# A change to a kernel

A Trainium2 kernel in raw Bass. Each change is traced through the code before it is run; then its result is given, and at the end why.

## The inputs

From the reference program:

~~~python
D_MODEL = 1024
BATCH = 1
SEQ = 512
DEPTH = 1
N_MIXERS = 2
RMS_EPS = 1e-6
DN_HEAD_DIM = 128
DN_HEADS = D_MODEL // DN_HEAD_DIM
DN_WIDTH = DN_HEADS * DN_HEAD_DIM
DN_CONV = 4
DN_CHUNK = 64
DN_IN = 4 * DN_WIDTH + 2 * DN_HEADS
SWA_HEAD_DIM = 64
SWA_HEADS = D_MODEL // SWA_HEAD_DIM
SWA_KV_HEADS = SWA_HEADS // 8
SWA_GROUP = SWA_HEADS // SWA_KV_HEADS
SWA_QKV = (SWA_HEADS + 2 * SWA_KV_HEADS) * SWA_HEAD_DIM
WINDOW = 128
SWA_BLOCK = WINDOW
NUM_BUCKETS = 32
MAX_DISTANCE = 128
D_FF = 4 * D_MODEL
N_DN_LAYERS = (DEPTH + N_MIXERS - 1) // N_MIXERS
N_SWA_LAYERS = DEPTH // N_MIXERS
NSA_HEADS = 8
NSA_KV_GROUPS = 2
NSA_HPG = NSA_HEADS // NSA_KV_GROUPS
NSA_HEAD_DIM = 64
NSA_WIDTH = NSA_HEADS * NSA_HEAD_DIM
NSA_KV_WIDTH = NSA_KV_GROUPS * NSA_HEAD_DIM
CMP_BLOCK = 32
CMP_STRIDE = 16
CMP_HIDDEN = 128
SLC_BLOCK = 64
SLC_TOPK = 16
WINDOW_2 = 512
N_BRANCH = 3
FORCED_SCORE = 1.0e4
MLA_HEADS = 8
MLA_NOPE_DIM = 64
MLA_ROPE_DIM = 32
MLA_V_DIM = 64
Q_BLOCK = 128
def setup_inputs(seed=0):
    out = dict(first_inputs(seed))
    for name, value in second_inputs(seed + 1).items():
        if name != "x":
            out[name + "_2"] = value
    return out
def setup_inputs(seed=0):
    import zlib
    import numpy as np
    out = dict(_drawn_inputs(seed))
    spreads = {}
    factors = {'norm_mix': 2.87,
     'norm_mlp': 3.322,
     'norm_final': 3.005,
     'dn_norm_w': 4.762,
     'ada_b_2': 8.0,
     'norm_g_2': 8.0,
     'cmp_pos_2': 8.0,
     'cmp_k_w1_2': 7.184,
     'cmp_k_w2_2': 6.742,
     'q_norm_g_2': 8.0,
     'w_q_up_2': 3.256,
     'kv_norm_g_2': 8.0,
     'final_norm_g_2': 2.818}
    for name, (base, spread) in spreads.items():
        noise = np.random.default_rng([zlib.crc32(name.encode()), seed]).standard_normal(out[name].shape)
        drawn = base * np.exp(spread * noise) if base else spread * noise
        out[name] = __import__('jax').numpy.asarray(drawn.astype(out[name].dtype))
    for name, factor in factors.items():
        out[name] = (out[name] * factor).astype(out[name].dtype)
    return out
~~~

## The kernel

This version passes the check below. Parts that the changes do not touch are left out, as marked.

~~~python
import itertools
from contextlib import ExitStack
import numpy as np
import concourse.bass as bass
from concourse import mybir
P = 128
D = 1024
T = 512
KT = D // P
CH = T // P
H = 8
FF = 4 * D
# ... lines 13 to 41 left out
N_NSA, N_STEPS = 64, 96
# ... lines 43 to 51 left out
def step_fill(i):
    if i < 2:
        return 6, 0
    return 4, 1 if Z_FIRST <= i < N_NSA and i % 4 else 2
def unit_hooks():
    hooks, made = {}, 0
    for i in range(Z_LAST):
        made += sum(step_fill(i))
# ... lines 60 to 68 left out
JOBS = {"rot ks": ("dve", "sin ks"), "turn vs": ("dve", "post vs"), "rot q0": ("dve", "sin q0"),
# ... lines 70 to 74 left out
        "block scores 1": ("dve", "scaled 1"), "latent sums": ("dve", "latent base"), "block turned 0": ("act", "ev block 0"),
        "block turned 1": ("act", "ev block 1"), "latent root 0": ("dve", "cq 1"), "latent root 1": ("dve", "ckv"),
# ... lines 77 to 142 left out
def build(nc, A, out, const_cols, const2_cols):
# ... lines 144 to 146 left out
    with ctx:
# ... lines 148 to 319 left out
        ps = ctx.enter_context(nc.psum_tensor("ps", [P, 8, T], F32))
# ... lines 321 to 325 left out
        for name in """ident_in const_in nm_in nm_tr nm_col ones_set ba_hi eps_set x_sq x_rms x_inv x_dg xtr xev rs_ps x_f h_hi h_lo vec_in vec_tr vec_col out_done w_hi w_lo w_used n_sq n_acc
# ... lines 327 to 334 left out
            e_sq e_add at_s at_mask at_max at_neg at_exp at_scale at_t at_tev at_lo at_o at_inv at_coef at_part at_done
# ... lines 336 to 342 left out
        STEPS = {
            "pe": ["mlp sums", "mlp across", "modulation", "positions turned", "square sums 2", "root 2 across",
                "rot ks", "turn vs", "rot q0", "turn gate", "rot kr", "rot kw", "turn vw", "square sums 1",
                "root 1 across", "rot q1", "swap k", "hidden k", "swap v", "hidden v", "rot q2", "second layer",
                "rotate kc", "rot q3", "block scores 0", "block scores 1", "latent sums", "block turned 0",
                "block turned 1", "latent root 0", "latent root 1", "block values 0", "block values 1",
# ... lines 349 to 370 left out
            "dve": ["mlp mean", "mlp inv", "mlp h 0", "mlp h 1", "mlp low 0", "mlp h 2", "mlp h 3", "mlp low 2",
# ... lines 372 to 376 left out
                "post kw", "post vw", "x base", "x normed 0", "x normed 1", "x normed 2", "sin q1", "post q1",
# ... lines 378 to 380 left out
                "sum inv", "coef", "probs", "latent base q", "latent base", "z 0", "cq 0", "cq 1", "ckv",
# ... lines 382 to 414 left out
        def after(eng, who, name):
            eng.wait_ge(s[who + "_steps"], step_count(who, name))
# ... lines 417 to 436 left out
        def step_key(i):
            if i < N_NSA:
                return "nsa", i // 16, i // 4 % 2, i // 8 % 2, i % 4
            return "mla", (i - N_NSA) // 4, None, None, i % 4
# ... lines 441 to 449 left out
        def combined(p):
            return (p + 1) // 4 if p < N_NSA // 2 else N_NSA // 8 + p - N_NSA // 2 + 1
# ... lines 452 to 496 left out
        def _(sp):
# ... lines 498 to 523 left out
            def decay_rows(use):
                if 2 <= use < H:
                    sp.wait_ge(s["clamped"], use - 1)
                elif use in (H, H + 1):
                    sp.wait_ge(s["clamped"], use - 1)
                elif use > H + 1:
# ... lines 530 to 550 left out
            for n in range(5, DN_UNITS + KT):
                if n < 8:
                    pass
                elif n < DN_UNITS:
# ... lines 555 to 614 left out
            def load_two(name):
# ... lines 616 to 622 left out
                elif name == "gk":
                    sp.dma_start(stage[:, slot, :, 0:MN], w_in2_T[:, :, AT_GATE:AT_GATE + MN]).then_inc(w_in[slot], 16)
                    sp.dma_start(stage[:, slot, :, MN:MD], w_in2_T[:, :, AT_KR:AT_KR + MR]).then_inc(w_in[slot], 16)
                elif name in ("oC", "oD"):
                    sp.dma_start(stage[:, slot, :, :].rearrange("p m c -> p (m c)"), w_out2_T[:, KH + 2 + (name == "oD"), :])\
                        .then_inc(w_in[slot], 16)
                elif name[0] == "o":
# ... lines 630 to 639 left out
            for name in UNITS2:
# ... lines 641 to 654 left out
                if name == "z6":
                    after(sp, "pe", "block turned 1")
# ... lines 657 to 672 left out
        def _(act):
# ... lines 674 to 801 left out
            def o_first(h, c):
# ... lines 803 to 805 left out
                elif h:
# ... lines 807 to 935 left out
            for m in range(KT):
                if m < KT - RING:
                    next_hi(U_MLP + (QUARTERS - 1) * 16 + KT + m, (U_MLP + m) % RING)
                elif m < KT - 1:
# ... lines 940 to 953 left out
            def taken(name):
# ... lines 955 to 959 left out
                elif name[0] == "c":
# ... lines 961 to 1019 left out
                kind, e, b, g, qt = step_key(i)
                keys, coef = (qt + 1) * P, ainv[:, i % 4:i % 4 + 1]
                act.wait_ge(s["at_inv"], i + 1)
                if kind == "nsa":
                    at = (g * 4 + e) * 3 + 1 + b
                    if i == 0:
                        after(act, "dve", "gates")
                    coef = acoef[:, i % 4:i % 4 + 1]
                    act.activation(coef, ainv[:, i % 4:i % 4 + 1], ACT.Copy, scale=gate2[:, qt, at:at + 1]).then_inc(s["at_coef"], 1)
                    act.wait_ge(s["at_coef"], i + 1)
                act.activation(prob[:, i % 2, 0:keys], prob[:, i % 2, 0:keys], ACT.Copy, scale=coef).then_inc(s["at_scale"], 1)
            def turned(i):
                act.wait_ge(s["at_t"], i + 1)
                if i >= 4:
                    act.wait_ge(s["at_o"], i // 2 - 1)
                act.activation(turned_tile(0, i), ps[:, 4, 0:(i % 4 + 1) * P], ACT.Copy).then_inc(s["at_tev"], 1)
            def block_tanh(w):
                name = f"hidden {'kv'[w]}"
                after(act, "pe", name)
                done(act.activation(hid[:, w, 0], aux_bank(name)[:, 0:2 * NCP].rearrange("p (g n) -> p g n", g=2),
                                    ACT.Tanh, scale=0.5), f"tanh {'kv'[w]}")
            def mix_high(k):
                after(act, "dve", f"mixed {k}")
                if k == 0:
                    act.wait_ge(s["w_used"], N2["z7"] + 1)
                done(act.activation(hhi[:, k], gated[:, k % 2], ACT.Copy), f"mix high {k}")
            def jobs(i):
                if i == 0:
                    value_high(1, "vw")
                if i == 2:
                    after(act, "pe", "root 1 across")
                    done(act.activation(rr1[:, :], aux_bank("root 1 across"), ACT.Copy), "ev root 1")
                if i in (12, 16):
                    block_tanh((12, 16).index(i))
                if i == 32:
                    after(act, "dve", "less max")
                    done(act.activation(csc[:, :, :], csc[:, :, :], ACT.Exp), "block exp")
                if i == 28:
                    after(act, "act", "ev cq1")
                    for w in range(2):
                        done(act.activation(csq[w][:, :], cn[:, w], ACT.Square), f"square cq{w}")
                if i == 32:
                    after(act, "act", "ev ckv")
                    done(act.activation(csq[2][:, :], cn[:, 2], ACT.Square), "square ckv")
                if i in (37, 38):
                    g = i - 37
                    after(act, "pe", f"block turned {g}")
                    done(act.activation(cpT[:, g], aux_bank(f"block turned {g}"), ACT.Copy), f"ev block {g}")
                if i in VALUE_STEP:
                    n = VALUE_STEP.index(i)
                    after(act, "pe", f"latent values {n}")
                    if n == 2:
                        after(act, "pool", "cos up 0")
                    if n == 4:
                        after(act, "dve", "mixed 3")
                    done(act.activation(v_mla[n // 4][:, n % 4, :, 0:DK], aux_bank(f"latent values {n}")[:, 0:4 * DK].rearrange("p (h d) -> p h d", h=4),
                                        ACT.Copy), f"latent values {n}")
                if i in ROPE_STEP:
                    g = ROPE_STEP.index(i)
                    after(act, "pe", f"q rope {g}")
                    if g:
                        after(act, "dve", "z 7")
                    done(act.activation(qraw[g][:, :], aux_bank(f"q rope {g}"), ACT.Copy), f"ev q rope {g}")
                for j in range(QH // 2):
                    for what, dst in enumerate((qm, km)):
                        if i == PAIR_STEP[j] + what:
                            name = f"{'qk'[what]} up {j}"
                            after(act, "pe", name)
                            if what and j < 2:
                                after(act, "pool", "key rows")
                            else:
                                act.wait_ge(s["at_s"], 32 * (j + 1) if j < 2 else N_NSA + 8 * (j - 1))
                            for r in range(2):
                                ins = act.activation(dst[group(r), 2 * j % 4 + r], aux_bank(name)[group(r)], ACT.Copy)
                            done(ins, f"ev {name}")
                if i in (70, 71):
                    for k in ((i - 70) * 2, (i - 70) * 2 + 1):
                        mix_high(k)
                if i in (76, 84, 92):
                    mix_high(4 + (76, 84, 92).index(i))
# ... lines 1100 to 1111 stand in the diff
                done(act.activation(hhi[:, KT - 1, tokens(x)], mixed(KT - 1)[:, tokens(x)], ACT.Copy), f"mix high {KT - 1} {x}")
            def squares(e, x):
                after(act, "pe", f"back {e} {x}")
                for c in (2 * x, 2 * x + 1):
                    if e:
                        after(act, "act", f"squares {e - 1} {c}")
                    done(act.activation(squared[:, c], ps[:, BACK_BANKS[e][x], c % 2 * BACK:(c % 2 + 1) * BACK],
                                        ACT.Square, accum_out=row_sums[:, c, e:e + 1]), f"squares {e} {c}")
            def out_root(x):
                after(act, "dve", f"row sums {x}")
                after(act, "act", "root table")
                done(act.activation(row_mean[:, 1, 2 * x:2 * x + 2], row_mean[:, 0, 2 * x:2 * x + 2], ACT.Sqrt,
                                    scale=1.0 / D, bias=K["eps"][:, 0:1]), f"out root {x}")
            def rows_scaled(c):
                after(act, "dve", f"out inv {c // 2}")
                done(act.activation(y[:, c, 0:D - BACK], y[:, c, 0:D - BACK], ACT.Copy, scale=row_mean[:, 2, c:c + 1]), f"y {c}")
            last_high(0)
            done(act.activation(row_mean[:, 3, 0:1], K["eps"][:, 0:1], ACT.Sqrt), "root table")
            last_high(1)
            for e in range(4):
                squares(e, 0)
            out_root(0)
            squares(0, 1)
            rows_scaled(0)
            squares(1, 1)
            rows_scaled(1)
            squares(2, 1)
            squares(3, 1)
            out_root(1)
            rows_scaled(2)
        @block.gpsimd
        def _(pool):
            def split_lo(n, slot, cols=P, ks=KT):
                pool.wait_ge(s["ba_hi"], 1) if known(n, 0) else pool.wait_ge(s["w_hi"], n)
                pool.tensor_tensor(wlo[:, slot, 0:ks, 0:cols], stage[:, slot, 0:ks, 0:cols], whi[:, slot, 0:ks, 0:cols],
                                   ALU.subtract).then_inc(s["w_lo"], 1)
            pool.memset(epsc[:, :], EPS).then_inc(s["eps_set"], 1)
            pool.memset(ones0[:, :], 1.0).then_inc(s["ones_set"], 1)
            for t in (lev32, lev64, inv, turned32, turned64):
                pool.memset(t[:, :, :], 0.0).then_inc(s["zeroed"], 1)
            pool.memset(invT[:, :, :, :], 0.0).then_inc(s["zeroed"], 1)
            pool.memset(blocks[:, :, :], 0.0).then_inc(s["zeroed"], 1)
            pool.memset(half_power[:, :], -0.5).then_inc(s["zeroed"], 1)
            pool.wait_ge(s["zeroed"], 8)
            pool.memset(blocks[:, :, :].rearrange("p r j -> p (r j)")[:, 0:BLK * BLK:BLK + 1], 1.0).then_inc(s["zeroed"], 1)
            pool.wait_ge(w_in[0], 16)
            pool.tensor_copy(whi[:, 0, :, 0:BA_N], stage[:, 0, :, 0:BA_N]).then_inc(s["ba_hi"], 1)
            split_lo(0, 0, BA_N)
            split_lo(1, 1)
            for n in range(2, 4):
                split_lo(n, n)
            def next_split(name):
                n = UNIT[name] + RING
                split_lo(n, n % RING)
            def clamp(h):
                pool.wait_ge(gcr_in[h % 2], h // 2 * 16 + 16)
                if h >= 2:
                    pool.wait_ge(s["low_ready"], h - 1)
                for c in range(CH):
                    ins = pool.tensor_scalar(dec[:, h % 2, c, :], gcrow[:, h % 2, c * P:(c + 1) * P], gcs[:, h, c:c + 1], 0.0,
                                             ALU.subtract, ALU.max)
                ins.then_inc(s["clamped"], 1)
            split_lo(RING, 0)
            for h in range(H):
                if h == 1:
                    clamp(0)
                if h:
                    clamp(h)
                next_split(f"k{h}")
            next_split("q0")
            next_split("v0")
            pool.wait_ge(s["k_norm"], 4 * H)
            pool.tensor_tensor(krs[:, :, :].rearrange("p h c -> p (h c)"), kss[:, :, :].rearrange("p h c -> p (h c)"),
                               half_power[:, :], ALU.pow).then_inc(s["k_root"], 1)
            for h in range(H - 2):
                next_split(f"z{h}")
            def out_low(h):
                pool.wait_ge(s["g_hi"], h + 1)
                pool.tensor_tensor(alo[0][:, h], gf[:, :], ahi[0][:, h], ALU.subtract).then_inc(s["g_lo"], 1)
            def out_power(h):
# ... lines 1192 to 1276 left out
            for i in range(N_STEPS):
                spine_units(i)
                if i == 1:
                    after(pool, "dve", "x base")
# ... lines 1281 to 1286 left out
                if i == 38:
                    after(pool, "dve", "latent base")
# ... lines 1289 to 1303 left out
        def _(dve):
# ... lines 1305 to 1667 left out
            for m in range(KT):
# ... lines 1669 to 1673 left out
                elif m < KT - 1:
# ... lines 1675 to 1702 left out
            after(dve, "pe", "positions turned")
# ... lines 1704 to 1811 left out
            def block_out(i, k):
                after(dve, "pe", f"block values {k}")
                dve.wait_ge(s["at_done"], combined((i - 5) // 2))
                done(dve.tensor_tensor(o_nsa[:, k, :], o_nsa[:, k, :], aux_bank(f"block values {k}"), ALU.add), f"block out {k}")
            def latent_base():
                after(dve, "pe", "latent sums")
                bank = aux_bank("latent sums")
                done(dve.tensor_scalar(lbase[:, 0:CH], bank[:, 0:CH], 4.0, EPS, ALU.mult, ALU.add), "latent base q")
                done(dve.tensor_scalar(lbase[:, CH:2 * CH], bank[:, CH:2 * CH], 8.0, EPS, ALU.mult, ALU.add), "latent base")
# ... lines 1821 to 1828 left out
            def mix(k):
                dve.wait_ge(s["at_done"], combined(N_NSA // 2 - 1 if k < 4 else N_NSA // 2 + 4 * (k - 3) - 1))
# ... lines 1831 to 1834 left out
            def out_sum(name):
# ... lines 1836 to 1840 left out
                elif name[1] != "A":
# ... lines 1842 to 1849 left out
            def most(i):
# ... lines 1851 to 1860 left out
                dve.tensor_scalar(aneg[:, c], amax[:, c], -(SCALE if i < N_NSA else SCALE_M), None, ALU.mult).then_inc(s["at_neg"], 1)
# ... lines 1862 to 1866 left out
            def turned_low(i):
                dve.wait_ge(s["at_tev"], i + 1)
                dve.tensor_tensor(turned_tile(1, i), ps[:, 4, 0:(i % 4 + 1) * P], turned_tile(0, i), ALU.subtract).then_inc(s["at_lo"], 1)
            def combine(p):
# ... lines 1871 to 1873 left out
                n, bank = combined(p), ps[:, 7, :] if kind == "nsa" else pair_cols(x)
# ... lines 1875 to 1879 left out
                    dve.tensor_tensor(head_rows(p), head_rows(p), bank[0:DK], ALU.add).then_inc(s["at_part"], 1)
                else:
                    dve.tensor_copy(head_rows(p), bank[0:DK]).then_inc(s["at_part"], 1)
                dve.wait_ge(s["at_part"], n)
                dve.tensor_tensor(head_rows(p), head_rows(p), bank[DK:2 * DK], ALU.add).then_inc(s["at_done"], 1)
            def latent_low(n):
                after(dve, "act", f"latent values {n}")
                v = v_mla[n // 4][:, n % 4]
                done(dve.tensor_tensor(v[:, :, DK:2 * DK], aux_bank(f"latent values {n}")[:, 0:4 * DK].rearrange("p (h d) -> p h d", h=4),
                                       v[:, :, 0:DK], ALU.subtract), f"latent low {n}")
            def jobs(i):
                if i == 1:
                    value_low(1, "vw")
                if i - 1 in VALUE_STEP:
                    latent_low(VALUE_STEP.index(i - 1))
                if 3 <= i < 11:
                    k = i - 3
                    after(dve, "act", "ev root 1")
                    done(dve.scalar_tensor_tensor(out=xT[:, k], in0=xT[:, k], scalar=V["norm_final"][:, k:k + 1],
                                                  in1=rr1[:, :], op0=ALU.mult, op1=ALU.mult), f"x normed {k}")
                if i in (5, 17, 21):
                    q = (5, 17, 21).index(i) + 1
                    rotated(f"q{q}", q2T[:, q], ("kw", "q1", "q2")[q - 1])
                if i in (9, 10, 13, 14):
                    window((i - 9) // 4, (i - 9) % 4)
                if i in (12, 16):
                    hidden((12, 16).index(i))
                if i == 19:
                    block_keys()
                if i == 20:
                    block_keys_rotated()
                if i == 1:
                    after(dve, "pe", "square sums 1")
                    done(dve.tensor_scalar(xbase[:, 0:CH], ps[:, 4, 0:CH], 1.0, EPS, ALU.mult, ALU.add), "x base")
                if i in (27, 31):
                    block_scaled((27, 31).index(i))
                if i == 32:
                    block_less_max()
                if i == 37:
                    latent_base()
                if i == 33:
                    block_sums()
                if i == 34:
                    after(dve, "dve", "seen")
                    block_probs()
                if i in (41, 42, 43, 44):
                    block_out(i, i - 41)
                if i == 39:
                    after(dve, "pe", "latent root 0")
                    for w in range(2):
                        done(dve.scalar_tensor_tensor(out=cn[:, w], in0=cn[:, w], scalar=V["q_norm_g_2"][:, w:w + 1],
                                                      in1=aux_bank("latent root 0"), op0=ALU.mult, op1=ALU.mult), f"cq {w}")
                if i == 40:
                    after(dve, "pe", "latent root 1")
                    done(dve.scalar_tensor_tensor(out=cn[:, 2], in0=cn[:, 2], scalar=V["kv_norm_g_2"],
                                                  in1=aux_bank("latent root 1"), op0=ALU.mult, op1=ALU.mult), "ckv")
                if i in HOOKS and HOOKS[i][0] == "z":
                    z_silu(int(HOOKS[i][1]))
                if i - 2 in ROPE_STEP:
                    g = ROPE_STEP.index(i - 2)
                    after(dve, "pe", f"rot up {g}")
                    done(dve.tensor_tensor(rsin[:, :], aux_bank(f"rot up {g}"), table[:, 2], ALU.mult), f"sin up {g}")
                if i in (57, 58, 59, 65, 77, 78, 79, 82):
                    h = (57, 58, 59, 65, 77, 78, 79, 82).index(i)
                    after(dve, "dve", f"sin up {h // 4}")
                    after(dve, "pool", f"cos up {h // 4}")
                    dve.wait_ge(s["at_s"], 16 * (h + 1) if h < 4 else N_NSA + 4 * (h - 3))
                    r = group(1 - h % 2)
                    done(dve.tensor_tensor(qm[r, h % 4], rcos[r, :], rsin[r, :], ALU.add), f"q ready {h}")
                if i in (69, 70):
                    for k in range((i - 69) * 2, (i - 69) * 2 + 2):
                        mix(k)
                if i in (75, 83, 91):
                    mix(4 + (75, 83, 91).index(i))
            def last_mix(x):
                dve.wait_ge(s["at_done"], combined(N_STEPS // 2 - 2 + x))
                if x == 0:
                    after(dve, "pool", f"mix low {KT - 3}")
                done(dve.scalar_tensor_tensor(out=mixed(KT - 1)[:, tokens(x)], in0=out_tile(KT - 1)[:, tokens(x)], scalar=0.5,
                                              in1=zs2[:, KT - 1, tokens(x)], op0=ALU.mult, op1=ALU.mult), f"mixed {KT - 1} {x}")
            def last_low(x):
                after(dve, "act", f"mix high {KT - 1} {x}")
                done(dve.tensor_tensor(hlo[:, KT - 1, tokens(x)], mixed(KT - 1)[:, tokens(x)], hhi[:, KT - 1, tokens(x)], ALU.subtract),
                     f"mix low {KT - 1} {x}")
# ... lines 1964 to 1973 stand in the diff
                    out_sum(f"oB{i - A_FIRST - 17}")
                if 5 <= i and i % 2:
                    combine((i - 5) // 2)
                if i == N_STEPS:
                    for m in range(4):
                        last_sum("C", m)
                if i == N_STEPS + 1:
                    last_sum("C", 4)
                    last_sum("C", 5)
                    last_mix(0)
                    last_sum("C", 6)
                    last_sum("C", 7)
                    last_low(0)
                jobs(i)
            combine(N_STEPS // 2 - 1)
            def half_sum(m, x):
                after(dve, "pe", f"oD{m} {x}")
                after(dve, "dve", f"sum oC{m}")
                done(dve.scalar_tensor_tensor(out=xT[:, m, tokens(x)], in0=last_bank(m)[:, tokens(x)],
                                              scalar=mod[:, 2 * KT + m:2 * KT + m + 1], in1=xT[:, m, tokens(x)],
                                              op0=ALU.mult, op1=ALU.add), f"sum oD{m} {x}")
            def raw_rows(e, x):
                after(dve, "act", f"squares {e} {2 * x + 1}")
                dve.wait_ge(s["grow_in"], 16)
                done(dve.tensor_tensor(y[:, 2 * x:2 * x + 2, e * BACK:(e + 1) * BACK],
                                       ps[:, BACK_BANKS[e][x], :].rearrange("p (c f) -> p c f", c=2),
                                       bc_mid(grow[:, e * BACK:(e + 1) * BACK], 2), ALU.mult), f"raw {e} {x}")
            def row_sum(x):
                after(dve, "act", f"squares 3 {2 * x + 1}")
                done(dve.tensor_reduce(row_mean[:, 0, 2 * x:2 * x + 2], row_sums[:, 2 * x:2 * x + 2, :], AX.X, ALU.add), f"row sums {x}")
            def out_inverse(x):
                after(dve, "act", f"out root {x}")
                done(dve.reciprocal(row_mean[:, 2, 2 * x:2 * x + 2], row_mean[:, 1, 2 * x:2 * x + 2]), f"out inv {x}")
                after(dve, "dve", f"out inv {x}")
            def last_rows(c):
                done(dve.scalar_tensor_tensor(out=y[:, c, D - BACK:], in0=ps[:, BACK_BANKS[3][c // 2], c % 2 * BACK:(c % 2 + 1) * BACK],
                                              scalar=row_mean[:, 2, c:c + 1], in1=grow[:, D - BACK:], op0=ALU.mult, op1=ALU.mult),
                     f"y last {c}")
            half_sum(0, 0)
            half_sum(1, 0)
            last_mix(1)
            half_sum(2, 0)
            last_low(1)
            half_sum(3, 0)
            for m in range(4, KT):
                half_sum(m, 0)
                if m % 2 == 0:
                    raw_rows((m - 4) // 2, 0)
            half_sum(0, 1)
            raw_rows(2, 0)
            half_sum(1, 1)
            row_sum(0)
            half_sum(2, 1)
            half_sum(3, 1)
            out_inverse(0)
            last_rows(0)
            half_sum(4, 1)
            raw_rows(0, 1)
            half_sum(5, 1)
            last_rows(1)
            half_sum(6, 1)
            raw_rows(1, 1)
            half_sum(7, 1)
            raw_rows(2, 1)
            row_sum(1)
            out_inverse(1)
            last_rows(2)
            last_rows(3)
            done(dve.tensor_scalar(y[:, 3, 0:D - BACK], y[:, 3, 0:D - BACK], row_mean[:, 2, 3:4], None, ALU.mult), "y 3")
        @block.tensor
        def _(pe):
            def unit_parts(n, slot, hi, lo, width=P, ready=None, ks=range(KT), bank=None):
                pe.wait_ge(s["w_lo"], n + 1)
                bank = ps[0:width, slot % 2, :] if bank is None else bank
                todo = [(k, w, x) for k in ks for w, x in ((whi, hi), (wlo, hi), (whi, lo))]
                for i, (k, w, x) in enumerate(todo):
                    if ready is not None and i % 3 == 0:
                        ready(k)
                    mm = pe.matmul(bank, w[:, slot, k - ks[0], 0:width], x[:, k], start=(i == 0), stop=(i == len(todo) - 1))
                    if i == len(todo) - 1:
# ... lines 2054 to 2127 left out
            def consumed(n):
# ... lines 2129 to 2131 left out
                elif name[0] == "z":
# ... lines 2133 to 2193 left out
            def fill(n):
                some(stream, n)
                filled[0] += n
            def fill_to(n):
                fill(max(0, n - filled[0]))
# ... lines 2199 to 2263 left out
            def v_new(h, c):
# ... lines 2265 to 2270 left out
                elif c:
# ... lines 2272 to 2299 left out
            fill(24)
            level_32a(0)
            fill(6)
            level_32b(0)
            k_rows(0)
            fill(6)
            level_64a(0)
            fill(6)
            level_64b(0)
            fill(6)
# ... lines 2310 to 2313 left out
            for h in range(H):
# ... lines 2315 to 2317 left out
                fill(F_A)
# ... lines 2319 to 2321 left out
                fill(F_A)
# ... lines 2323 to 2326 left out
                fill(3 if ahead else F_A)
# ... lines 2328 to 2330 left out
                fill(3)
                o_first(h, 1)
                state_sum(h, 1)
                fill(F_A)
                o_rows(h, 1)
                state_read(h, 2)
                fill(F_A)
                v_new(h, 2)
                fill(3)
# ... lines 2340 to 2343 left out
                fill(F_A)
# ... lines 2345 to 2348 left out
                fill(3 if ahead else F_A)
# ... lines 2350 to 2352 left out
                fill(3)
                o_first(h, 3)
                o_rows(h, 3)
                fill(F_A)
                if ahead:
                    qk_products(g)
                    q_sums(g)
                    fill(F_A)
                    v_rows(g)
                    fill_to(48 * (g + 1))
            fill(15)
            out_turn(H - 1)
            fill(4 * 3 * (H - 1))
# ... lines 2366 to 2392 left out
            def up_units(q):
# ... lines 2394 to 2402 left out
                for m in range(first, KT):
                    if m < 2:
                        pe.wait_ge(s["res"], q * KT + KT - 1 + m)
                    elif not first or m > 2:
# ... lines 2407 to 2438 left out
            done(pe.transpose(ps[:, 4, P:P + CMP_HALF], cpos[0:CMP_HALF, :], ident[0:CMP_HALF, 0:CMP_HALF]),
                 "positions turned")
# ... lines 2441 to 2527 left out
            def block_turned(g):
                job = f"block turned {g}"
# ... lines 2530 to 2635 left out
                                   ready=(lambda k: after(pe, "pool", f"mix low {k}")) if m == 0 else None)
                for m in tiles:
                    after(pe, *UNIT_READER[UNITS2[UNITS2.index(f"oB{m}") - 2]])
                    yield from two(f"oB{m}", ks=range(KH, KH + 2),
                                   ready=(lambda k: after(pe, "pool", f"mix low {k}")) if m == 0 else None)
            def last_products(part, m):
                n, x = N2[f"o{part}"], KH + 2 + "CD".index(part)
                after(pe, "dve", f"sum o{part}{m - 2}" if m >= 2 else f"sum o{'BC'['CD'.index(part)]}{KT - 2 + m}")
                if m == 0:
                    pe.wait_ge(s["w_lo"], n + 1)
                    after(pe, "act", f"mix high {x}")
                for j, (w, h) in enumerate(((whi, hhi), (wlo, hhi), (whi, hlo))):
                    if m == 0 and j == 2:
                        after(pe, "pool" if part == "C" else "dve", f"mix low {x}")
                    mm = pe.matmul(last_bank(m), w[:, n % RING, m], h[:, x], start=(j == 0), stop=(j == 2))
                    if j == 2:
                        done(mm, f"o{part}{m}")
                    yield
            def last_fillers():
                for m in tiles:
                    yield from last_products("C", m)
            stream = itertools.chain(fillers(), out_fillers(), last_fillers())
            def fill(i, n):
                if i < Z_LAST or A_FIRST <= i:
                    some2(n)
            def jobs(i):
                if i == 0:
                    turn("vw")
                    square_sums_1()
                if i == 2:
                    job_free(pe, "root 1 across")
                    after(pe, "pool", "inv 1")
                    done(across(aux_bank("root 1 across"), nrec[:, CH:2 * CH]), "root 1 across")
                if i in (5, 17, 21):
                    rotate(f"q{(5, 17, 21).index(i) + 1}")
                if i in (9, 13):
                    swap((9, 13).index(i))
                if i in (12, 16):
                    hidden((12, 16).index(i))
                if i == 19:
                    second_layer()
                if i == 20:
                    rotate_kc()
                if 24 <= i < 32 and i % 2:
                    block_scores((i - 24) // 4, (i - 24) // 2)
                if 34 <= i < 38:
                    latent_sums(i - 34)
                if i in (37, 38):
                    block_turned(i - 37)
                if i in (39, 40):
                    latent_root(i - 39)
                if 41 <= i < 45:
                    block_values(i - 41)
                if i in VALUE_STEP:
                    latent_values(VALUE_STEP.index(i))
                if i in ROPE_STEP:
                    project_rope(ROPE_STEP.index(i))
                if i - 1 in ROPE_STEP:
                    project_rot(ROPE_STEP.index(i - 1))
                if i in PAIR_STEP:
                    project_q(PAIR_STEP.index(i))
                if i - 1 in PAIR_STEP:
                    project_k(PAIR_STEP.index(i - 1))
            def scores(i):
                kind, e, b, g, qt = step_key(i)
                if i >= 2:
                    pe.wait_ge(s["at_exp"], i - 1)
                bank = ps[:, 2 + i % 2, :]
                if kind == "nsa":
                    if qt == 0 and g == 0:
                        after(pe, "dve", f"post {('ks', 'kw')[b]}")
                        after(pe, "dve", f"post q{e}")
                    q, k = q2T[:, e, qt * P:(qt + 1) * P], kz[b][:, g, 0:(qt + 1) * P]
                else:
                    if qt == 0:
                        after(pe, "dve", f"q ready {e}")
                        after(pe, "act", f"ev k up {e // 2}")
                        pe.wait_ge(s["kr_in"], 64)
                    q, k = qm[:, e % 4, qt * P:(qt + 1) * P], km[:, e % 4, 0:(qt + 1) * P]
                pe.matmul(bank[:, 0:(qt + 1) * P], q, k, start=True, stop=True).then_inc(s["at_s"], 1)
# ... lines 2716 to 2721 stand in the diff
                    mm = pe.transpose(ps[:, 4, c * P:(c + 1) * P], prob[:, i % 2, c * P:(c + 1) * P], ident)
                mm.then_inc(s["at_t"], 1)
            def values(p):
                kind, e, b, g, x = pair_key(p)
                opens, shuts = kind == "mla" or (x, b) == (0, 0), kind == "mla" or (x, b) == (1, 1)
                n, bank = 2 * x + 1, pair_cols(x)
                pe.wait_ge(s["at_lo"], 2 * p + 2)
                if kind == "mla":
                    pe.wait_ge(s["at_done"], combined(max(p - 2, N_NSA // 2 - 1)))
                elif p >= 4 and p % 4 == 0:
                    pe.wait_ge(s["at_done"], combined(p - 1))
                if kind == "nsa" and x == 0 and g == 0 and e == 0:
                    after(pe, "dve", f"post {('vs', 'vw')[b]}")
                if p in (N_NSA // 2, N_NSA // 2 + 8):
                    after(pe, "dve", f"latent low {3 if p == N_NSA // 2 else 7}")
                for part in range(2):
                    t = turned_at(part, p)
                    both = t[:, 0:2 * n * P].rearrange("p (j c i) -> p j c i", j=2, c=n)
                    for c in range(n):
                        pe.matmul(bank.rearrange("p (j i) -> p j i", j=2), v_tile(p, c), both[:, :, c, :],
                                  start=opens and part == 0 and c == 0, stop=False)
                    mm = pe.matmul(bank[:, P:2 * P], v_tile(p, n), t[:, 2 * n * P:(2 * n + 1) * P], start=False, stop=shuts and part == 1)
                mm.then_inc(s["at_o"], 1)
# ... lines 2745 to 2756 stand in the diff
                    values(i // 2 - 2)
            def half_products(m, x):
                n, k = N2["oD"], KT - 1
                if x == 0:
                    after(pe, "dve", f"sum oD{m - 2} 0" if m >= 2 else f"sum oC{KT - 2 + m}")
                else:
                    after(pe, "dve", f"sum oD{m - 2} 1" if m >= 2 else f"sum oD{KT - 2 + m} 0")
                if m == 0:
                    pe.wait_ge(s["w_lo"], n + 1)
                    after(pe, "act", f"mix high {k} {x}")
                for j, (w, h) in enumerate(((whi, hhi), (wlo, hhi), (whi, hlo))):
                    if m == 0 and j == 2:
                        after(pe, "dve", f"mix low {k} {x}")
                    mm = pe.matmul(last_bank(m)[:, tokens(x)], w[:, n % RING, m], h[:, k, tokens(x)], start=(j == 0), stop=(j == 2))
                done(mm, f"oD{m} {x}")
            def back(m, x):
                after(pe, "dve", f"sum oD{m} {x}")
                e = m // 2
                if m == KT - 2:
                    after(pe, "dve", f"raw 0 {x}")
                for c in (2 * x, 2 * x + 1):
                    at = c % 2 * BACK + m % 2 * P
                    mm = pe.transpose(ps[:, BACK_BANKS[e][x], at:at + P], xT[:, m, c * P:(c + 1) * P], ident)
                if m % 2:
                    done(mm, f"back {e} {x}")
            half_products(0, 0)
            half_products(1, 0)
            for m in range(2, KT):
                half_products(m, 0)
                back(m - 2, 0)
            for m in tiles:
                half_products(m, 1)
                back(KT - 2 + m if m < 2 else m - 2, int(m >= 2))
            back(KT - 2, 1)
            back(KT - 1, 1)
_INS = ["x", "norm_mix", "norm_mlp", "norm_final", "dn_w_in", "dn_conv_w", "dn_a_log", "dn_dt_bias", "dn_norm_w",
        "dn_w_out", "mlp_w_up", "mlp_w_down", "c_2", "positions_2", "ada_w_2", "ada_b_2", "norm_g_2", "w_in_2",
        "cmp_pos_2", "cmp_k_w1_2", "cmp_k_w2_2", "cmp_v_w1_2", "cmp_v_w2_2", "q_norm_g_2", "w_q_up_2",
        "kv_norm_g_2", "w_kv_up_2", "w_out_2", "final_norm_g_2"]
def kernel(**inputs):
    import concourse.bacc as bacc
    from concourse.bass_utils import run_bass_kernel_spmd
    nc = bacc.Bacc("TRN2", target_bir_lowering=False, num_devices=1)
    arrays, A = {}, {}
    def give(name, a):
        arrays[name] = a
        A[name] = nc.dram_tensor(name, a.shape, mybir.dt.from_np(a.dtype), kind="ExternalInput").ap()
    for name in _INS:
        give(name, np.ascontiguousarray(inputs[name]))
    consts, cols = shape_constants()
    give("consts", consts)
    consts2, cols2 = shape_constants_2()
    give("consts2", consts2)
    out = nc.dram_tensor("out", (T, D), mybir.dt.float32, kind="ExternalOutput").ap()
    build(nc, A, out, cols, cols2)
    r = run_bass_kernel_spmd(nc, [arrays], core_ids=[0])
    return r.results[0]["out"].reshape(1, T, D)
~~~

## The check

Each version is built for the chip and then run in the instruction-level simulator with its race detector on. The run must end, and the outputs must be finite and agree with the reference within bounds. A version can fail by a data race, a semaphore race, a deadlock, NaN or inf, wrong values, a read of memory that it has not written, or a refusal by the build. The simulator fills memory that was never written with NaN and refuses most reads of bytes that still belong to an earlier tile.

## Change 1, to the kernel above

~~~diff
--- before.py
+++ after.py
@@ -1100,12 +1100,12 @@
             for i in range(N_STEPS + 2):
                 if i < N_STEPS:
                     spine_units(i)
+                if i >= 2:
+                    turned(i - 2)
                 if 1 <= i <= N_STEPS:
                     scaled(i - 1)
                 if i < N_STEPS:
                     soft(i)
-                if i >= 2:
-                    turned(i - 2)
                 jobs(i)
             def last_high(x):
                 after(act, "dve", f"mixed {KT - 1} {x}")
@@ -1964,10 +1964,10 @@
             for i in range(N_STEPS + 3):
                 if 1 <= i <= N_STEPS:
                     weigh(i - 1)
-                if i >= 3:
-                    turned_low(i - 3)
                 if i < N_STEPS:
                     most(i)
+                if 2 <= i < N_STEPS + 2:
+                    turned_low(i - 2)
                 if A_FIRST < i <= A_FIRST + 16 and (i - A_FIRST) % 2 == 0:
                     out_sum(f"oA{(i - A_FIRST) // 2 - 1}")
                 if A_FIRST + 17 <= i <= A_FIRST + 24:
@@ -2716,6 +2716,8 @@
             def turned(i):
                 qt = i % 4
                 pe.wait_ge(s["at_scale"], i + 1)
+                if i == 0:
+                    after(pe, "dve", "x base")
                 if i:
                     pe.wait_ge(s["at_lo"], i)
                 for c in range(qt + 1):
@@ -2745,12 +2747,13 @@
             for i in range(N_STEPS + 3):
                 if i < N_STEPS:
                     scores(i)
-                    fill(i, step_fill(i)[0])
-                    jobs(i)
                 elif i < N_STEPS + 2:
                     fill(i, 6)
                 if 2 <= i < N_STEPS + 2:
                     turned(i - 2)
+                if i < N_STEPS:
+                    fill(i, step_fill(i)[0])
+                    jobs(i)
                 if 2 <= i < N_STEPS + 2:
                     fill(i, step_fill(i)[1] if i < N_STEPS else 6)
                 if i >= 4 and i % 2 == 0:
~~~

### Trace

1. The hunks, in order.
- ACT loop: `turned(i - 2)` moves ahead of `scaled(i - 1)` and `soft(i)`. It touches bank 4, the turned tiles, `at_t`, `at_o` and `at_tev`.
- DVE loop: `turned_low(i - 3)` before `most(i)` becomes `turned_low(i - 2)` after it, for trips 2 to 97. It touches bank 4, `at_tev` and `at_lo`.
- PE `turned`: at i == 0 an extra wait on DVE "x base".
- PE loop: for i < 96, `fill` and `jobs(i)` move behind `turned(i - 2)`. For i = 96 and 97, `fill(i, 6)` stays ahead of it.

2. First trips, bank 4. `square_sums_1` runs in PE jobs(0), and DVE jobs(1) reads `ps[:, 4, 0:CH]` for "x base". PE trip 2 now transposes step 0 into bank 4 before jobs(2), whose wait on pool "inv 1" used to come first. Could it overwrite unread sums? The added `after(pe, "dve", "x base")` closes that. DVE trip 1 has no `turned_low`, so "x base" does not depend on trip 2.

3. Bank 4 reuse and tile reuse. PE `turned(i)` waits `at_lo >= i`, hence for `turned_low(i-1)`, which itself waited on `at_tev`. Both readers are finished. ACT overwrites a turned tile only after `at_o >= i // 2 - 1`; for i = 10 that means values 0 to 3, the last issued at PE trip 10, before PE turned(10) at trip 12. Both orders rest on semaphores.

4. A middle trip, i = 50. PE does scores(50), needing `at_exp >= 49` from soft(48), then turned(48), needing `at_scale >= 49` from ACT trip 49 and `at_lo >= 48` from turned_low(47) in DVE trip 49. ACT trip 50 waits for `at_t >= 49`, then scales 49. DVE trip 50 weighs 49, takes the maximum of 50, and waits for `at_tev >= 49`. PE reaches turned(48) without anything from DVE trip 50, so no cycle closes here. Moving the fill later is harmless to jobs that need fills of the same trip.

5. The tail differs, because its first fill still precedes `turned`. What does `fill(96, 6)` execute? The out stream has eight A tiles of 4 × 3 matmuls (96), eight B tiles of 2 × 3 (48), and eight C tiles of 3 (24). `step_fill` gives 4 + 2 = 6 per trip from `A_FIRST`. The value of `A_FIRST` is left out, as is the head of the out stream, but the printed hooks constrain it: A sums come every two trips through `A_FIRST + 16`, B sums every trip through `A_FIRST + 24`, and C sums 0 to 3 at 96, 4 to 7 at 97. With 168 = 6 × (96 − A_FIRST) + 24, `A_FIRST` is 72.

6. At 72, PE trip 96 starts `last_products`: the first six pulls are C0 and C1. C1 waits, by `f"sum o{'BC'['CD'.index(part)]}{KT - 2 + m}"`, for "sum oB7". DVE issues that as `out_sum(f"oB{i - A_FIRST - 17}")` with i = 96, in trip 96.

7. What stands before it in DVE trip 96? weigh(95), no `most`, then the new `turned_low(94)`, which waits `at_tev >= 95`. ACT gives that increment in turned(94), which waits `at_t >= 95`. PE gives that in turned(94) at trip 96, behind `fill(96, 6)`. PE is stopped at C1 inside that fill. The cycle is PE C1 → DVE sum oB7 → DVE turned_low(94) → ACT turned(94) → PE turned(94) → PE C1. Before the change, DVE trip 96 held only turned_low(93), so it could proceed.

8. Does a different `A_FIRST` break the cycle? At 71, C0 and C1 run at trip 95 and the first fill of 96 holds C2, waiting on "sum oC0". `last_sum("C", 0)` is also in DVE trip 96 behind turned_low(94), giving the same cycle. At 73, DVE trip 96 would wait for C1, while C1 waits for "sum oB7" in DVE trip 97; the original would already hang. At 70, C2 stands in the first fill of trip 95 and needs a DVE trip 96 sum, behind old turned_low(93); again the original hangs. So by these waits 71 and 72 are the values left, and both close the cycle now.

9. Other places. `combine` at trip 97 follows values(46) from PE trip 96, and ACT's last turned(95) follows PE trip 97; neither adds an earlier fault. The operands are unchanged in kind, so no build refusal is indicated.

10. Weighing: bank 4 and the tile reuse remain ordered. The cycle at trip 96 rests on in-order streams and waits alone, so it occurs on every schedule. The forecast is a hang near the end of the attention loop.

Verdict before the run: it deadlocks (chance of passing: 4 in 100).

### Result

The version failed with a data race.

~~~text
PsumBankConflict: PSUM bank conflict (core 0): PE WRITE(ps) and the earlier DVE READ(ps) both use PSUM bank 7, partitions 0-31, and nothing orders them: the earlier instruction is DVE instruction #1116 and engine PE is only synchronized with DVE instructions through #1115.
Prior Instruction I-6297 : DVE TensorCopy wait:S[at_o]>=33 out=[dt.float32@o_mla_176_set:[[2048, 64], [1, 256]]] in=[dt.float32@ps_set+3584:[[4096, 64], [1, 256]]]  update:S[at_part]++1
Current Instruction I-12055 :  PE Matmult wait:S[at_done]>=8 out=[dt.float32@ps_set+3840:[[4096, 128], [1, 256]]] in=[dt.float32r@probT_137_set:[[1024, 128], [384, 2], [1, 128]], dt.float32r@v_mla0_158_set:[[2048, 128], [1, 128]]] start_tensor_calc=True stop_tensor_calc=False tile_size=(128, 128) tile_position=(0, 0) 
~~~

## Trying a fix

PE is about to write bank 7 from column 256 (3840 = 7 * 512 + 256) after waiting at_done >= 8: this is values(33), since combined(31) is 8. The earlier DVE copy, waiting at_o >= 33, is combine(32), which reads columns 0 to 255 of that bank. values(33) also waits at_lo >= 68, for turned_low(67). Formerly that stood in DVE trip 70, behind combine(32) of trip 69; the moved call in the DVE loop puts it in trip 69, ahead of combine. Every later MLA pair loses the same order. A repair must put combine(p - 1) before values(p) again. A wider wait in values would do that, but would leave the trip-96 cycle of steps 6 to 8. Placing turned_low(i - 2) behind the sums and combine, just before jobs(i), serves both.

~~~diff
--- before.py
+++ after.py
@@ -1967,6 +1967,4 @@
                 if i < N_STEPS:
                     most(i)
-                if 2 <= i < N_STEPS + 2:
-                    turned_low(i - 2)
                 if A_FIRST < i <= A_FIRST + 16 and (i - A_FIRST) % 2 == 0:
                     out_sum(f"oA{(i - A_FIRST) // 2 - 1}")
@@ -1985,4 +1983,6 @@
                     last_sum("C", 7)
                     last_low(0)
+                if 2 <= i < N_STEPS + 2:
+                    turned_low(i - 2)
                 jobs(i)
             combine(N_STEPS // 2 - 1)
~~~

The at_lo count that values(p) awaits now follows combine(p - 1), up to values(47). In trip 96 DVE reaches sum oB7 without turned_low(94), so C1 can run; the sums of C2 and C3 need PE turned(94), which needs only turned_low(93). In trip 97, C6 needs turned_low(94), already done. The risk is a left-out wait or bank use that relied on the old timing; the printed orders close, so a pass is likely. Chance of passing: 84 in 100.

The patched version passed the check.

The pass shows that the check found no race or hang; the patched version was not run on a chip. The patch cures the race, with `turned_low` ahead only of `jobs(i)`. It gives up a low half that could start before that trip's sums and combine. "which needs only turned_low(93)" is false: `turned(94)` also waits for `at_scale` 95, which ACT gives in trip 95, so the conclusion drawn from it stands. The cycle at trip 96 was never run and rests on left-out lines. The wait in `values` could be widened too.

## Why change 1 failed

The rule is one bank and one quadrant, not one address: the Trainium skill's PSUM page says that two engines there collide even at disjoint columns. A chip that overlaps them raises `PSUM_COLLISION`, and a colliding reader mostly gets wrong data, so a chip could be harmed too. Before the change only DVE queue order behind `at_lo` protected these lines; the `at_done` wait in `values` reached one pair too few.

The trace in hindsight. No step visited bank 7. Step 3 checked only bank 4 and the turned tiles. Step 9 noted that `combine` "follows values(46)" but never asked what orders a combine's read before the next `values`. Putting p = 33 into the two printed waits and comparing the DVE trips of `turned_low` and `combine` shows the gap.

Step 10 ranked the hang first, though the race comes at PE trip 70 and the claimed hang only at 96. Its "on every schedule" also leaned on an inferred `A_FIRST`. The hang itself is likely real but was not run: the printed counts support 72.

To carry over. When an instruction that increments a semaphore moves earlier on its queue, list every wait on that semaphore and check which neighbours it also covered by queue order, including reads of other columns in the same PSUM bank.
